# A change to a kernel

A Trainium2 kernel in raw Bass. Each change is traced through the code before it is run; then its result is given, and at the end why.

## The inputs

From the reference program:

~~~python
D_MODEL = 1024
BATCH = 1
SEQ = 512
DEPTH = 2
DEC_BATCH = 8
DEC_SEQ = 8
PAST_LEN = 2048
PAGE_SIZE = 128
N_A_LAYERS = DEPTH // 2
N_B_LAYERS = DEPTH - N_A_LAYERS
A_EXPAND = 128
A_HEADS = D_MODEL // A_EXPAND
A_DK = A_EXPAND
A_DV = D_MODEL // A_HEADS
A_CHUNK = 64
B_HEADS = 16
B_HEAD_DIM = D_MODEL // B_HEADS
Q_BLOCK = 128
D_FF = ((8 * D_MODEL // 3 + 255) // 256) * 256
RMS_EPS = 1e-6
MASK_VALUE = -1e30
MIN_F = 1e-30
kernel_name = 'hgrn2_fox_yoco_step'
F32 = jnp.float32
_drawn_inputs = setup_inputs
def setup_inputs(seed: int = 0) -> dict:
    key = jax.random.key(seed)
    ks = jax.random.split(key, 24)
    n_pages = PAST_LEN // PAGE_SIZE
    n_used = DEC_BATCH * n_pages
    n_pool = (5 * n_used + 3) // 4
    res = (2 * DEPTH) ** -0.5
    sd = D_MODEL ** -0.5
    def nrm(k, shape, s):
        return s * jax.random.normal(k, shape, F32)
    def gain(k, shape):
        return 1.0 + 0.05 * jax.random.normal(k, shape, F32)
    page_table = jax.random.permutation(ks[6], n_pool)[:n_used].reshape(DEC_BATCH, n_pages).astype(jnp.int32)
    return {
        'x_prompt': nrm(ks[0], (BATCH, SEQ, D_MODEL), 1.0),
        'x_sample': nrm(ks[1], (DEC_BATCH, DEC_SEQ, D_MODEL), 1.0),
        'state_hgrn': nrm(ks[2], (N_A_LAYERS, DEC_BATCH, A_HEADS, A_DK, A_DV), 0.5),
        'cache_k': nrm(ks[3], (n_pool, PAGE_SIZE, B_HEADS, B_HEAD_DIM), 1.0),
        'cache_v': nrm(ks[4], (n_pool, PAGE_SIZE, B_HEADS, B_HEAD_DIM), 1.0),
        'cache_logf': jax.nn.log_sigmoid(3.0 + jax.random.normal(ks[5], (n_pool, PAGE_SIZE, B_HEADS), F32)),
        'page_table': page_table,
        'a_norm': gain(ks[7], (N_A_LAYERS, D_MODEL)),
        'a_w_in': nrm(ks[8], (N_A_LAYERS, D_MODEL, 2 * A_HEADS * A_DK + 2 * A_HEADS * A_DV), sd),
        'a_lb': nrm(ks[9], (N_A_LAYERS, A_HEADS * A_DK), 0.5),
        'a_onorm': gain(ks[10], (N_A_LAYERS, A_DV)),
        'a_w_out': nrm(ks[11], (N_A_LAYERS, A_HEADS * A_DV, D_MODEL), sd * res),
        'kv_norm': gain(ks[12], (D_MODEL,)),
        'w_kvf': nrm(ks[13], (D_MODEL, 2 * B_HEADS * B_HEAD_DIM + B_HEADS), sd),
        'b_f': 3.0 + nrm(ks[14], (B_HEADS,), 0.1),
        'k_norm': gain(ks[15], (B_HEAD_DIM,)),
        'b_norm': gain(ks[16], (N_B_LAYERS, D_MODEL)),
        'b_wq': nrm(ks[17], (N_B_LAYERS, D_MODEL, B_HEADS * B_HEAD_DIM), sd),
        'q_norm': gain(ks[18], (N_B_LAYERS, B_HEAD_DIM)),
        'b_wo': nrm(ks[19], (N_B_LAYERS, B_HEADS * B_HEAD_DIM, D_MODEL), sd * res),
        'ffn_norm': gain(ks[20], (DEPTH, D_MODEL)),
        'w_gate_up': nrm(ks[21], (DEPTH, D_MODEL, 2 * D_FF), sd),
        'w_down': nrm(ks[22], (DEPTH, D_FF, D_MODEL), (D_FF ** -0.5) * res),
    }
def setup_inputs(seed=0):
    import zlib
    import numpy as np
    out = dict(_drawn_inputs(seed))
    spreads = {}
    factors = {'cache_logf': 2.934, 'a_onorm': 3.198, 'b_norm': 8.0, 'q_norm': 8.0}
    for name, (base, spread) in spreads.items():
        noise = np.random.default_rng([zlib.crc32(name.encode()), seed]).standard_normal(out[name].shape)
        drawn = base * np.exp(spread * noise) if base else spread * noise
        out[name] = __import__('jax').numpy.asarray(drawn.astype(out[name].dtype))
    for name, factor in factors.items():
        out[name] = (out[name] * factor).astype(out[name].dtype)
    return out
~~~

## The kernel

This version passes the check below. Parts that the changes do not touch are left out, as marked.

~~~python
from contextlib import ExitStack
import numpy as np
import concourse.bass as bass
from concourse import mybir
F32 = mybir.dt.float32
F32R = mybir.dt.float32r
I32 = mybir.dt.int32
ACT = mybir.ActivationFunctionType
ALU = mybir.AluOpType
AX = mybir.AxisListType
P = 128
D = 1024
KD = D // P
# ... lines 14 to 16 left out
T = SEQ + NS
# ... lines 18 to 91 left out
class FirstNorm:
    def __init__(self, k, st, gain, room):
        self.k, self.gain = k, gain
        flat, late = k.xT[:].rearrange("p k n -> p (k n)"), k.fh_plain[:, 2 * KD * T:2 * KD * T + 2 * D]
        late = late.rearrange("p (c f n) -> p c f n", c=2, f=KD)
        kept = flat[:, KD * T - 2 * D:].rearrange("p (f c n) -> p c f n", f=KD, c=2)
# ... lines 98 to 101 left out
        self.gainrow, self.junk = room[0:1, 0:D], room[:, D:3 * D].rearrange("p (a f n) -> p a f n", a=2, f=KD)
# ... lines 103 to 107 left out
        self.one, self.warm = room[0:1, 3 * D:3 * D + P], room[0:1, 3 * D + P:3 * D + P + 1]
# ... lines 109 to 212 left out
        bank = self.raw_bank(f)
# ... lines 214 to 228 left out
def hgrn_layer(k, gain, next_weights):
    nc, ps = k.nc, k.ps
    names = ("high", "low", "used", "evicted", "squashed", "floored", "keyed", "ones", "prefix", "suffix", "early", "late", "decayed", "even",
             "turned", "scored", "rowed", "keyrows", "picked", "attended", "placed", "masked", "read", "state", "advanced",
             "output", "squared", "meant", "logged", "rstd", "gain", "gated", "yhigh", "ylow", "consts", "sloaded", "pstored", "stored",
# ... lines 234 to 238 left out
    Q, F, V, G = range(UNITS)
# ... lines 240 to 243 left out
    with ExitStack() as st:
# ... lines 245 to 258 left out
        S, s0 = sb("S", [P, 4, P]), sb("s0", [P, NB, P])
# ... lines 260 to 269 left out
        xh, xl = k.fh[:, 0:KD, :], k.fh[:, KD:2 * KD, :]
# ... lines 271 to 274 left out
        with nc.Block() as block:
# ... lines 276 to 316 left out
            def _(pe):
# ... lines 318 to 337 left out
                def scores(h):
# ... lines 339 to 343 left out
                    if h > 0:
                        if turns[h] == 6:
                            pe.wait_ge(e["logged"], h)
# ... lines 347 to 407 left out
                def means(h):
                    pe.wait_ge(e["squared"], h + 1)
                    pe.wait_ge(e["advanced"], h + 1)
                    if h == H - 1:
                        pe.wait_ge(e["logged"], h)
# ... lines 413 to 454 left out
            def _(act):
# ... lines 456 to 508 left out
                def head_rstd(h):
                    rs = outs[h][1]
                    act.wait_ge(e["meant"], h + 1)
                    act.activation(halves(rs[:]), ps[:, 6:8, 0:HALF], ACT.Ln, bias=k.eps[:, 0:1]).then_inc(e["logged"], 1)
                    act.wait_ge(e["logged"], h + 1)
# ... lines 514 to 585 left out
            def _(dve):
                STEPS = LEVELS + 1
# ... lines 588 to 721 left out
class PastDecay:
# ... lines 723 to 739 left out
    def room(self, st, x_at):
        k = self.k
        flat = k.xT[:].rearrange("p k n -> p (k n)")
        self.gathered, self.neg = flat[:, 0:PAST], flat[:, PAST:2 * PAST]
# ... lines 744 to 757 left out
    def store_rows(self, sp):
        sp.wait_ge(self.high, 4)
        sp.wait_ge(self.low, 4)
        for part in range(2):
            sp.dma_start(self.k.neg_decay[:, part], self.parts[:, part].bitcast(F32)).then_inc(self.stored, 16)
# ... lines 763 to 865 left out
class Pages:
    HOMES = 13
    EARLY, IN_STREAM = 7, 4
    LAG = 20
    STEPS = NB * PAGES // 2
# ... lines 871 to 893 left out
    def load(self, sp, l, number=None):
        which, m = self.order[l]
        if number is None:
# ... lines 897 to 902 left out
def attention(k, kf, qf, vrows, oT, past, pages, row_stored, room):
    nc, ps = k.nc, k.ps
    e = {n: k.sem("at_" + n) for n in (
        "const", "fixed", "selected", "filled", "scored", "saved", "mx", "max", "exp", "sum", "inv", "queries", "tailed",
        "vnew", "mixed", "om", "newrows", "headed", "cleared")}
    u = {n: k.sem("pa_" + n) for n in (
        "const", "rounded", "ones", "qhigh", "khigh", "qlow", "klow", "rows", "scored", "max", "exp", "inv", "scaled", "mixed", "done")}
# ... lines 910 to 933 left out
    def enter_units(n):
        if unit_pair(n - 1) is not None:
# ... lines 936 to 995 left out
    vn, ptt, headrow = room[:, 0:D], room[:, D:D + P], room[0:2 * BH, D + P:D + 2 * P]
    pages.add([far[:, 0, :], far[:, 1, :], vrows[:, 4, :]])
    assert len(pages.homes) == pages.HOMES
    sample = lambda flat: flat.rearrange("p (j n) -> p j n", j=KD)[:, :, SEQ:T]
# ... lines 1000 to 1011 left out
    with nc.Block() as block:
        @block.sync
        def _(sp):
            AHEAD = pages.HOMES // 4 + 2
            def page(l):
                number = pages.number(sp, l)
                if l >= pages.HOMES:
# ... lines 1019 to 1021 left out
                    else:
                        sp.wait_ge(e["mixed"], m + 1)
# ... lines 1024 to 1031 left out
            def new_values(c):
                if c >= 1:
                    sp.wait_ge(e["mixed"], c * PAGES)
# ... lines 1035 to 1053 left out
            for part in range(2):
                sp.dma_start(rown[part * BH:(part + 1) * BH].bitcast(F32), k.neg_new[part].rearrange("(b r) n -> r b n", r=BH)
# ... lines 1056 to 1064 left out
            for n in range(LAST + AHEAD):
                b = (n - AHEAD + 1) // SEQ_STEPS + 1
                if (n - AHEAD + 1) % SEQ_STEPS == 0 and 2 <= b < NB:
                    row(b)
                j = (n - AHEAD - 3 - FIRST_UNIT) // PAIR_STEPS + 1
                if (n - AHEAD - 3 - FIRST_UNIT) % PAIR_STEPS == 0 and 1 <= j < KD:
                    unit_rows(j)
                for c in range(NB):
                    if n == (mixed_last[c - 1] + AHEAD if c else AHEAD):
# ... lines 1074 to 1080 left out
        def _(pe):
# ... lines 1082 to 1142 left out
            def mix(m):
# ... lines 1144 to 1159 left out
                mm.then_inc(e["mixed"], 1)
# ... lines 1161 to 1193 left out
            def unit_mix(t):
# ... lines 1195 to 1203 left out
                mm.then_inc(u["mixed"], 1)
            for n in range(LAST + 1):
# ... lines 1206 to 1209 left out
                if turned is not None and n < KSTEPS:
# ... lines 1211 to 1222 left out
                if t is not None:
                    unit_score(2 * t)
                    unit_score(2 * t + 1)
                if turned is not None and n >= KSTEPS:
# ... lines 1227 to 1232 left out
                if turned is not None:
# ... lines 1234 to 1237 left out
        def _(act):
# ... lines 1239 to 1262 left out
            def probability(c, g):
                n = ring["prob", c, g]
                act.wait_ge(e["filled"], n + 1)
                if c > 0:
                    act.wait_ge(e["mixed"], (c - 1) * PAGES + 4 * g + 4)
# ... lines 1268 to 1287 left out
            def unit_copy(w):
                n, x = width(w), ring["unit", w]
                act.wait_ge(e["filled"], x + 1)
                if w >= 2:
                    act.wait_ge(u["mixed"], w // 2)
                act.activation(upt[:, 0, 0:n], ring_bank(x)[:, 0:n], ACT.Copy).then_inc(copied["act"], 1)
            def output(j):
                act.wait_ge(u["mixed"], 4 * j + 4)
                act.activation(oT[:, j * T:j * T + SEQ], ps[:, OUT_BANK, :], ACT.Copy).then_inc(u["done"], 1)
            act.wait_ge(past.shifted, 128)
            for n in range(LAST + 1):
# ... lines 1299 to 1310 left out
                if turned is not None and n < KSTEPS:
# ... lines 1312 to 1316 left out
                if n >= KSTEPS:
# ... lines 1318 to 1320 left out
                    if turned is not None:
                        unit_copy(2 * turned)
                if t is not None:
# ... lines 1324 to 1345 left out
        def _(pool):
            raw, high, low = (r[:, 0:KD, :] for r in k.ring)
            pool.memset(room[:, 0:D + P], 0.0).then_inc(e["cleared"], 1)
# ... lines 1349 to 1370 left out
        def _(dve):
# ... lines 1372 to 1402 left out
            def probability(c, g):
                n = ring["prob", c, g]
                dve.wait_ge(e["filled"], n + 1)
                if c > 0:
                    dve.wait_ge(e["mixed"], (c - 1) * PAGES + 4 * g + 4)
                dve.tensor_copy(pp[:, 4 * g:4 * g + 4, :], ring_bank(n).rearrange("p (a n) -> p a n", a=4)
                                ).then_inc(copied["dve"], 1)
            def new_probabilities(c):
                n = ring["new", c]
                dve.wait_ge(e["filled"], n + 1)
                if c > 0:
                    dve.wait_ge(e["mixed"], c * PAGES)
# ... lines 1415 to 1424 left out
            def outputs(c):
                dve.wait_ge(e["inv"], c + 1)
                dve.wait_ge(e["mixed"], (c + 1) * PAGES)
# ... lines 1428 to 1449 left out
            def unit_copy(w):
                n, x = width(w), ring["unit", w]
                dve.wait_ge(e["filled"], x + 1)
                if w >= 2:
                    dve.wait_ge(u["mixed"], w // 2)
# ... lines 1455 to 1459 left out
            for n in range(LAST + 1):
# ... lines 1461 to 1471 left out
                if turned is not None and n < KSTEPS:
# ... lines 1473 to 1483 left out
                if turned is not None and n >= KSTEPS:
                    unit_copy(2 * turned + 1)
                if t is not None:
# ... lines 1487 to 1490 left out
                if t is not None:
# ... lines 1492 to 1500 left out
class Split:
    def __init__(self, k, oT, high, low):
        self.k, self.o, self.high, self.low = k, oT[:].rearrange("p (k n) -> p k n", n=T), high, low
        self.rounded, self.rest = k.sem("sr_high"), k.sem("sr_low")
# ... lines 1505 to 1507 left out
    def vector(self, dve):
        for f in range(KD):
            dve.wait_ge(self.rounded, f + 1)
            dve.tensor_tensor(self.low[:, f, :], self.o[:, f, :], self.high[:, f, :].bitcast(F32), ALU.subtract).then_inc(self.rest, 1)
A22, A11, S1, S3, A12, S2, S4 = range(7)
def fast_products():
    return ((A11, 0, 0), (S1, 1, 2), (S2, 4, 0), (A12, 2, 1), (S3, 5, 0), (S4, 3, 2), (A22, 6, 0))
def trunk(k, name, gains, layer, w_first, split=None, heads=None, ready=0, begun=0, small=None, spilled=False):
    nc, ps, gain = k.nc, k.ps, gains[f"ffn{layer}"]
    e = {n: k.sem(f"{name}_{n}") for n in (
        "weighed", "high", "low", "used", "freed", "streamed", "squared", "added", "summed", "logged", "rstd", "xhigh", "xlow",
        "gated", "silu", "scaled", "product", "parthigh", "partlow", "poollow", "multiplied", "taken", "snapped", "gained", "crossed",
        "combhigh", "comblow", "hhigh", "hlow", "folded")}
    loaded = [k.sem(f"{name}_loaded{s}") for s in range(2)]
    fetched, later = ([k.sem(f"{name}_{n}{s}") for s in range(2)] for n in ("fetched", "later"))
    summed_up = [k.sem(f"{name}_sums{s}") for s in range(2)]
    restored = [k.sem(f"{name}_restored{f}") for f in range(KD)] if spilled else []
    chunks = [(0, 4), (4, 10), (10, 16), (16, KF)]
    C = len(chunks)
    ROWS = KD // 2
    UNITS = [("o", f) for f in range(KD)]
    for c, (first, end) in enumerate(chunks):
        UNITS += [("g", i) for i in range(first + (1 if c else 0), end)]
        if c < C - 1:
            UNITS += [("g", end)]
        UNITS += [("d", c, j) for j in range(ROWS)]
    TAIL = len(UNITS)
    if heads:
        UNITS += [("f", 0)] + [(g, j) for g in "qkv" for j in range(KD)]
    N = len(UNITS)
    sources = {"o": (w_first, 0), "f": (k.w["w_kvf"], 2 * D), "q": (k.w["b_wq"][0], 0), "k": (k.w["w_kvf"], 0), "v": (k.w["w_kvf"], D)}
    sh, sl = k.fh[:, 0:KD, :], k.fh[:, KD:2 * KD, :]
    def kind(n):
        return UNITS[n][0] if 0 <= n < N else ""
    def width(n):
        return BH if kind(n) == "f" else P
    def plain(n):
        return n if n < KD else KD + n - TAIL
    def bank(n):
        return 2 * (plain(n) % 2)
    PRODUCTS = fast_products()
    fast = list(range(KD, TAIL))
# ... lines 1550 to 1556 stand in the diff
        return kind(n) == "d" and kind(n - 1) == "g" and chunk_of[UNITS[n - 1][1]] == UNITS[n][1]
    def downs(n):
        order = ((A11, 0, 0), (A12, 0, 1), (S1, 1, 0), (A22, 1, 1))
        return [order[x] for x in ((0, 2, 1, 3) if own(n) else (0, 1, 2, 3))]
    def block_at(n, pos):
        return PRODUCTS[pos][0] if kind(n) == "g" else downs(n)[pos][0]
    def steps(n):
        return len(PRODUCTS) if kind(n) == "g" else 4
    def closing(n, tile):
        return max(pos for pos in range(4) if downs(n)[pos][1] == tile)
    step_at = [(n - KD, pos) for n in fast for pos in range(steps(n))]
    STEPS = len(step_at)
    base = [step_at.index((m, 0)) for m in range(F)] + [STEPS]
    by_pool = [0]
    for m, _ in step_at:
        by_pool.append(by_pool[-1] + (kind(KD + m) == "d"))
    def fetches(m):
        return 16 * 4 * (m // 2 + 1)
    def gates_before(m, parity=None):
        return sum(kind(KD + x) == "g" and parity in (None, x % 2) for x in range(m + 1))
    def place(m, pos):
        return ps[:, BANKS[m % 2][PRODUCTS[pos][2]], 0:HALF]
    def pairs_of(n):
        if kind(n) == "g":
            return list(range(KD // 2))
        first, end = chunks[UNITS[n][1]]
        return list(range(first // 2, end // 2))
    def out_banks(n, tile):
        return DOWN_BANKS[tile][(n - KD) % 2]
    def mixed(n):
        return UNITS[n - 1][1] if kind(n - 1) == "g" else None
    take, snap = {}, {}
    for n in fast:
        m = n - KD
        if mixed(n) is not None:
            take[m - 1, 6] = len(take)
        if kind(n) == "d":
            for tile in sorted(range(2), key=lambda x: closing(n, x)):
                take[m, closing(n, tile)] = len(take)
            continue
        for pos in (4, 5):
            take[m, pos] = len(take)
        for pos in range(3):
            snap[m, pos] = len(snap)
    def last_take(m):
        return take[m, 6 if kind(KD + m) == "g" else 3]
    def wait_low(eng, s):
        if by_pool[s]:
            eng.wait_ge(e["poollow"], by_pool[s])
        if s > by_pool[s]:
            eng.wait_ge(e["partlow"], s - by_pool[s])
    def combined(t):
        return 3 * (t // 2) + t % 2
    def crossings(t):
        return 4 * (t // 2) + t % 2
    with ExitStack() as st:
        sb = lambda n, shape, dt=F32: k.sb(st, f"{name}_{n}", shape, dt)
        wraw, wh, wl = k.ring
        flat = lambda ap: ap.rearrange("p k n -> p (k n)")
        rings = [flat(wraw[:])] + [flat(r[:]) for r in k.ring_plain]
        if small is None:
            small = sb("small", [P, 7 * T])
            up = k.fh_plain[:, 21 * T:22 * T]
        else:
            up = small[:, 7 * T:8 * T]
        gate = ps[:, 4:6, 0:HALF]
        kept = small[:, 0:2 * T].rearrange("p (s a n) -> p s a n", s=2, a=2)
        sq, up = small[:, 0:2 * T].rearrange("p (a n) -> p a n", a=2), up.rearrange("p (a n) -> p a n", a=2)
        even = small[:, 2 * T:2 * T + 3 * HALF].rearrange("p (b n) -> p b n", b=3)
        odd = small[:, 2 * T + 3 * HALF:6 * T].rearrange("p (b n) -> p b n", b=5)
        rstd = small[:, 6 * T:7 * T]
        if heads:
            heads.room(st, nc.alloc_sbuf_tensor_at("ai_parts", [P, 4, T], F32R, offset=nc.sbuf_base - 4 * 7 * T))
            heads.past.room(st, k.xT_at)
        else:
            turned, copied, stored, ended = (k.sem("y_" + n) for n in ("turned", "copied", "stored", "ended"))
            rows = [r[:, 0:5 * SEQ].rearrange("p (c n) -> p c n", c=5) for r in (k.xh_plain, k.xl_plain)]
# ... lines 1634 to 1640 stand in the diff
            return most, more
        def combination(t, part, b):
            most, more = blocks_of(part)
            return most[:, b, t // 2, :] if b < 4 else more[:, b - 4, t // 2, :]
        def combinations(t, part, group):
            most, more = blocks_of(part)
            return (most[:, 0:2, t // 2, :], more[:, 0:3, t // 2, :], most[:, 2:4, t // 2, :])[group]
        def hidden(i, part):
            return k.fh[:, part * HRING + i % HRING, :]
        def entered(i):
            return (odd if i % 2 else even)[:, 0:2, :]
        def source(group):
            return (even[:, 0:3:2, :], odd[:, 2:5, :], odd[:, 0:2, :])[group]
        def groups(t):
            return (1, 2) if t % 2 else (0,)
        def part(tile, n):
            first = plain(n) % 2 * KD
            return tile[:, first:first + KD, 0:width(n)]
        def out(n):
            return ps[0:width(n), bank(n):bank(n) + 2, 0:HALF]
        def operand(m, which, count=1):
            w = len(pairs_of(KD + m)) * P
            tile = (4 * which if which < A12 else {A12: 16, S2: 38, S4: 60}[which]) if m % 2 == 0 else 22 + 4 * which + (6 if which >= A12 else 0)
            r, at = divmod(tile, KF)
            ap = rings[r][:, at * P:(at + 4 * count) * P].rearrange("p (x n) -> p x n", x=count)[:, :, 0:w]
            return ap if count > 1 else ap[:, 0, :].rearrange("p (q n) -> p q n", n=P)
        def slot(s, part):
            return slots[part][s % SLOTS][:, 0:len(pairs_of(KD + step_at[s][0])) * P].rearrange("p (q n) -> p q n", n=P)
        def mean_bank(r):
            return 4 if r else 6
        def turned_bank(f):
            return 0 if f == KD - 1 else 4
        with nc.Block() as block:
            @block.sync
            def _(sp):
                def load(n):
                    if n < ready:
                        return
                    w, first = sources[kind(n)]
                    i = UNITS[n][1]
                    if n >= TAIL and plain(n) < KD + 2:
                        wait_low(sp, base[F - 1])
                    elif n >= 2:
                        sp.wait_ge(e["low"], plain(n) - 1)
                    sp.dma_start(part(wraw, n), w.rearrange("(k p) n -> p k n", p=P)[:, :, first + i * P:first + i * P + width(n)]
                                 ).then_inc(loaded[plain(n) % 2], 16)
                def fetch(n):
# ... lines 1688 to 1692 left out
                    else:
                        wait_low(sp, base[m - 1])
# ... lines 1695 to 1724 left out
                        sp.wait_ge(copied, end)
                        sp.dma_start(y_prompt[:, :, cols], rows[first // 4][:, 0:4, at]).then_inc(stored, 16)
                        sp.dma_start(y_sample[:, cols], rows[first // 4][0:NS, 4, at]).then_inc(stored, 16)
                    sp.wait_ge(ended, 1)
                    sp.dma_start(y_sample[:, D - P:D], rows[1][0:NS, 4, SEQ - P:SEQ]).then_inc(stored, 16)
                    sp.wait_ge(stored, 96)
            @block.tensor
            def _(pe):
                def mean(r):
                    pe.wait_ge(e["added"], (KD - 1) * (r + 1))
                    if r > 0:
                        pe.wait_ge(e["product"], KF)
                    for a in range(2):
                        mm = pe.matmul(ps[:, mean_bank(r) + a, 0:HALF], k.mean[:], rstd[:, a * HALF:(a + 1) * HALF], start=True, stop=True)
                    mm.then_inc(e["summed"], 1)
                def unit(n):
                    if plain(n) >= 2:
                        pe.wait_ge(e["freed"], plain(n) - 1)
                    if TAIL <= n < TAIL + 2:
                        pe.wait_ge(e["taken"], last_take(F - 2 + n - TAIL) + 1)
                    pe.wait_ge(e["low"], plain(n) + 1)
                    high, low = (sh, sl) if kind(n) == "o" else (k.xh, k.xl)
                    first = plain(n) % 2 * KD
                    for t in range(begun if n == 0 else 0, KD):
                        if split and n == 0:
                            pe.wait_ge(split.rest, t + 1)
                        if n == TAIL:
                            pe.wait_ge(e["xlow"], t + 1)
                            if t == 5:
                                mean(1)
                        for i, (wt, ap) in enumerate(((wh, high), (wh, low), (wl, high))):
                            for a in range(2):
                                mm = pe.matmul(ps[0:width(n), bank(n) + a, 0:HALF], wt[:, first + t, 0:width(n)],
                                               ap[:, t, a * HALF:(a + 1) * HALF], start=t == 0 and i == 0, stop=t == KD - 1 and i == 2)
                    mm.then_inc(e["used"], 1)
                def banks_ready(n, pos):
                    m = n - KD
                    if pos == 0:
                        if m >= 2:
                            pe.wait_ge(e["taken"], last_take(m - 2) + 1)
                        else:
                            pe.wait_ge(e["freed"], KD - 1 + m)
                    if m == 0 and pos == 1:
                        pe.wait_ge(e["freed"], KD)
                    if kind(n) == "d":
                        if pos == min(x for x in range(4) if downs(n)[x][1] == 1):
                            pe.wait_ge(e["taken"], last_take(m - 1) + 1)
                        return
                    if kind(n - 1) == "d" and pos == (0 if m % 2 else 1):
                        pe.wait_ge(e["taken"], last_take(m - 1) + 1)
                    if pos in (2, 4, 5):
                        pe.wait_ge(e["snapped"], snap[m, {2: 0, 4: 2, 5: 1}[pos]] + 1)
                    if pos == 6:
                        pe.wait_ge(e["taken"], take[m, 4] + 1)
                def block_ready(n, pos):
                    s = base[n - KD] + pos
                    if kind(n) == "d":
                        pe.wait_ge(e["poollow"], by_pool[s + 1])
                    else:
                        pe.wait_ge(e["partlow"], s + 1 - by_pool[s + 1])
                    return [slots[i][s % SLOTS] for i in range(2)]
                def product(n, pos):
                    m, pairs = n - KD, pairs_of(n)
                    _, b, _ = PRODUCTS[pos]
                    banks_ready(n, pos)
                    high, low = block_ready(n, pos)
                    for t, q in enumerate(pairs):
                        if m == 0:
                            pe.wait_ge(e["comblow"], combined(2 * q) + (1 if b < 2 else 2 if b >= 4 else 3))
                        at = slice(t * P, (t + 1) * P)
                        for i, (wt, part) in enumerate(((high, 0), (high, 1), (low, 0))):
                            mm = pe.matmul(place(m, pos), wt[:, at], combination(2 * q, part, b), start=pos in (0, 1, 3) and t == 0 and i == 0,
                                           stop=t == len(pairs) - 1 and i == 2, skip_group_check=True)
                    mm.then_inc(e["multiplied"], 1)
                def down(n, pos):
                    pairs = pairs_of(n)
                    _, tile, x = downs(n)[pos]
                    opens = pos == min(y for y in range(4) if downs(n)[y][1] == tile)
                    closes = pos == closing(n, tile)
                    banks_ready(n, pos)
                    high, low = block_ready(n, pos)
                    first = out_banks(n, tile)
                    for t, q in enumerate(pairs):
                        i = 2 * q + x
                        if UNITS[n][2] == 0:
                            pe.wait_ge(e["hlow"], i + 1)
                        at = slice(t * P, (t + 1) * P)
                        for y, (wt, part) in enumerate(((high, 0), (high, 1), (low, 0))):
                            for a in range(2):
                                mm = pe.matmul(ps[:, first + a, 0:HALF], wt[:, at], hidden(i, part)[:, a * HALF:(a + 1) * HALF],
# ... lines 1815 to 1826 left out
                for n in range(N):
                    if n not in fast:
                        unit(n)
                    else:
                        for pos in range(steps(n)):
# ... lines 1832 to 1845 left out
            def _(act):
                def round_weights(n):
# ... lines 1848 to 1850 left out
                        act.sem_inc(e["high"], 1)
                        return
                    if n >= TAIL:
                        act.wait_ge(e["weighed"], n - TAIL + 1)
                    else:
                        act.wait_ge(loaded[n % 2], (n - ready) // 2 * 16 + 16)
                    if n == TAIL:
                        wait_low(act, STEPS)
                    elif n != TAIL + 1 and n >= 2:
                        act.wait_ge(e["used"], plain(n) - 1)
                    act.activation(part(wh, n), part(wraw, n), ACT.Copy).then_inc(e["high"], 1)
                def round_part(s):
                    if s >= STEPS:
                        return
                    m, pos = step_at[s]
                    which = block_at(KD + m, pos)
                    if s >= SLOTS:
                        act.wait_ge(e["multiplied"], s - SLOTS + 1)
                    if pos == 0:
                        act.wait_ge(fetched[m % 2], fetches(m))
                    if kind(KD + m) == "g":
                        gates = gates_before(m)
                        if which == A12:
                            act.wait_ge(later[m % 2], 16 * gates_before(m, m % 2))
                        if which in (S1, S3):
                            act.wait_ge(summed_up[m % 2], 16 * gates_before(m, m % 2))
                        if which in (S2, S4):
                            act.wait_ge(e["folded"], 2 * gates - (1 if which == S2 else 0))
                    act.activation(slot(s, 0), operand(m, which), ACT.Copy).then_inc(e["parthigh"], 1)
                def round_combinations(t):
                    act.wait_ge(e["crossed"], crossings(t) + (3 if t % 2 else 1))
                    for g in groups(t):
                        act.activation(combinations(t, 0, g), source(g), ACT.Copy).then_inc(e["combhigh"], 1)
                def round_hidden(i):
                    act.wait_ge(e["product"], i + 1)
                    if i >= HRING:
                        act.wait_ge(e["multiplied"], base[unit_at["d", chunk_of[i - HRING], ROWS - 1] - KD + 1])
                    act.activation(halves(hidden(i, 0)), entered(i), ACT.Copy).then_inc(e["hhigh"], 1)
                def stream(f):
                    act.wait_ge(e["streamed"], f + 1)
                    if f % 2 == 0 and f > 0:
# ... lines 1892 to 1899 stand in the diff
                        act.wait_ge(e["product"], KF)
                    if f % KD == 0:
                        act.activation(rstd[:], k.xT[:, 0, :], ACT.Square).then_inc(e["squared"], 1)
                        return
                    if f % KD >= 3 or f > KD:
                        act.wait_ge(e["added"], f // KD * (KD - 1) + max(f % KD - 2, 0))
                    act.activation(sq[:, f % 2, :], k.xT[:, f % KD, :], ACT.Square).then_inc(e["squared"], 1)
                def finished(n):
                    j = UNITS[n][2]
                    for a in range(2):
                        act.wait_ge(e["taken"], take[n - KD, closing(n, a)] + 1)
                        act.activation(k.xh[:, 2 * j + a, :], k.xT[:, 2 * j + a, :], ACT.Copy).then_inc(e["xhigh"], 1)
                    for a in range(2):
                        square(KD + 2 * j + a)
                def root(r):
                    act.wait_ge(e["summed"], r + 1)
                    act.activation(halves(rstd[:]), ps[:, mean_bank(r):mean_bank(r) + 2, 0:HALF], ACT.Ln, scale=1.0 / KD, bias=k.eps[:, 0:1]).then_inc(e["logged"], 1)
                    act.wait_ge(e["logged"], r + 1)
                    act.activation(rstd[:], rstd[:], ACT.Exp, scale=-0.5).then_inc(e["rstd"], 1)
                def snapshot(n, pos):
                    m, i = n - KD, UNITS[n][1]
                    dst = (kept[:, i % 2, 0, :], up[:, i % 2, :], kept[:, i % 2, 1, :])[pos]
                    if i > 1:
                        act.wait_ge(e["product"], i - 1)
                    elif pos == 0:
                        act.wait_ge(e["added"], KD - 1)
                    act.wait_ge(e["multiplied"], base[m] + pos + 1)
                    act.activation(dst, place(m, pos), ACT.Copy).then_inc(e["snapped"], 1)
                def silu(i):
                    act.wait_ge(e["gated"], i + 1)
                    act.activation(gate, gate, ACT.Silu).then_inc(e["silu"], 1)
                def copy_out(f):
                    act.wait_ge(turned, f + 1)
                    cols = slice(f % 4 * P, (f % 4 + 1) * P)
                    mm = act.activation(rows[f // 4][:, 0:4, cols], ps[:, turned_bank(f), :].rearrange("p (c n) -> p c n", c=4), ACT.Copy)
                    if f == KD - 1:
                        mm.then_inc(copied, 1)
                        act.wait_ge(copied, KD)
                        act.dma_start(k.out["y_prompt"].rearrange("b (c p) d -> p (b c) d", p=P)[:, :, D - P:D], rows[1][:, 0:4, cols]
                                      ).then_inc(stored, 16)
                        return
# ... lines 1941 to 1945 left out
                for n in range(N):
                    if kind(n) == "o":
# ... lines 1948 to 1952 left out
                        if n == KD - 1:
                            for s in range(1, AHEAD):
                                round_part(s)
                    elif n in fast:
                        for pos in range(steps(n)):
                            if kind(n) == "g" and pos < 3:
                                snapshot(n, pos)
                            round_part(base[n - KD] + pos + AHEAD)
                            if pos == 0 and mixed(n) is not None:
                                round_hidden(mixed(n))
# ... lines 1963 to 1987 left out
            def _(pool):
# ... lines 1989 to 1994 left out
                def low_block(n, pos):
                    s = base[n - KD] + pos
# ... lines 1997 to 2001 left out
                for n in range(N):
# ... lines 2003 to 2017 left out
                    pool.tensor_tensor(part(wl, n), part(wraw, n), part(wh, n).bitcast(F32), ALU.subtract).then_inc(e["low"], 1)
# ... lines 2019 to 2021 left out
            def _(dve):
                def weigh(n):
# ... lines 2024 to 2027 left out
                    dve.tensor_tensor(part(wraw, n), part(wraw, n), rows[:].unsqueeze(2).broadcast_to([P, KD, width(n)]), ALU.mult
                                      ).then_inc(e["weighed"], 1)
                def low_part(s):
                    if s >= STEPS or kind(KD + step_at[s][0]) == "d":
                        return
                    m, pos = step_at[s]
                    dve.wait_ge(e["parthigh"], s + 1)
                    dve.tensor_tensor(slot(s, 1), operand(m, PRODUCTS[pos][0]), slot(s, 0).bitcast(F32), ALU.subtract).then_inc(e["partlow"], 1)
                def fold(n, which):
                    if kind(n) != "g":
                        return
                    m = n - KD
                    if which == S2:
                        dve.wait_ge(summed_up[m % 2], 16 * gates_before(m, m % 2))
                        if m >= 2:
                            wait_low(dve, base[m - 1])
                    else:
                        dve.wait_ge(later[m % 2], 16 * gates_before(m, m % 2))
                        dve.wait_ge(e["folded"], 2 * gates_before(m) - 1)
                    dve.tensor_tensor(operand(m, which), operand(m, S1 if which == S2 else A12), operand(m, A11 if which == S2 else S2), ALU.add
                                      ).then_inc(e["folded"], 1)
# ... lines 2049 to 2071 left out
                def low_hidden(i):
                    dve.wait_ge(e["hhigh"], i + 1)
                    dve.tensor_tensor(halves(hidden(i, 1)), entered(i), halves(hidden(i, 0)).bitcast(F32), ALU.subtract).then_inc(e["hlow"], 1)
# ... lines 2075 to 2082 left out
                def residual(n, tile):
# ... lines 2084 to 2088 left out
                    dve.wait_ge(e["multiplied"], base[m] + pos + 1)
                    dve.tensor_tensor(x, x, ps[:, first:first + 2, 0:HALF], ALU.subtract).then_inc(e["taken"], 1)
                def second_up(n):
                    m, i = n - KD, UNITS[n][1]
                    dve.wait_ge(e["snapped"], snap[m, 1] + 1)
                    dve.wait_ge(e["multiplied"], base[m] + 5)
                    dve.tensor_tensor(up[:, i % 2, :], up[:, i % 2, :], place(m, 4), ALU.add).then_inc(e["taken"], 1)
                def gates(n):
                    m, i = n - KD, UNITS[n][1]
                    dve.wait_ge(e["snapped"], snap[m, 2] + 1)
                    dve.wait_ge(e["multiplied"], base[m] + 6)
                    if i > 0:
                        dve.wait_ge(e["scaled"], i)
                    dve.tensor_tensor(gate, kept[:, i % 2], ps[:, BANKS[m % 2][1]:BANKS[m % 2][1] + 2, 0:HALF], ALU.add).then_inc(e["taken"], 1)
                def gated(n):
                    m, i = n - KD, UNITS[n][1]
                    dve.wait_ge(e["taken"], take[m, 5] + 1)
                    if i == 0:
                        dve.wait_ge(e["rstd"], 1)
                    dve.tensor_tensor(gate, gate, halves(rstd[:]), ALU.mult).then_inc(e["gated"], 1)
                def scale_gate(i):
                    dve.wait_ge(e["silu"], i + 1)
                    dve.tensor_tensor(kept[:, i % 2], gate, halves(rstd[:]), ALU.mult).then_inc(e["scaled"], 1)
                def multiply(i, m):
                    dst = entered(i)
                    dve.wait_ge(e["scaled"], i + 1)
                    if i < 2:
                        dve.wait_ge(e["comblow"], combined(KD))
                    else:
                        dve.wait_ge(e["hlow"], i - 1)
                    dve.wait_ge(e["multiplied"], base[m + 1])
                    dve.tensor_tensor(dst[:, 0, :], kept[:, i % 2, 0, :], place(m, 6), ALU.mult).then_inc(e["taken"], 1)
                    dve.tensor_tensor(dst[:, 1, :], kept[:, i % 2, 1, :], up[:, i % 2, :], ALU.mult).then_inc(e["product"], 1)
                if split:
                    split.vector(dve)
                for n in range(N):
                    if kind(n) == "o":
                        if n == KD - 1:
                            low_part(0)
                        add(n)
                        cross(n)
                        for g in range(len(groups(n))):
                            low_combinations(n, g)
                        if n > 0:
                            accumulate(n)
# ... lines 2134 to 2142 stand in the diff
                                for tile in range(2):
                                    if pos == closing(n, tile):
                                        residual(n, tile)
                            elif pos == 4:
                                second_up(n)
                            elif pos == 5:
                                gates(n)
# ... lines 2150 to 2162 stand in the diff
                                        accumulate(KD + f)
                            if n == TAIL - 1 and pos in (1, 3):
                                weigh(TAIL + (pos - 1) // 2)
                            if kind(n) == "g" and pos == 6:
                                scale_gate(UNITS[n][1])
                        if heads and n == TAIL - 1:
                            for f in (KD - 2, KD - 1):
                                low(f)
                            for f in (KD - 2, KD - 1):
                                accumulate(KD + f)
                    else:
                        weigh(n + 2)
                        if n == TAIL:
                            dve.wait_ge(e["rstd"], 2)
                        heads.copy_out(dve, n - TAIL, out(n), rstd, e["used"], plain(n) + 1, e["freed"])
                        heads.vector(dve, n - TAIL)
                if heads:
                    for n in range(N, N + 3):
                        heads.vector(dve, n - TAIL)
                else:
                    dve.wait_ge(turned, KD)
                    dve.tensor_copy(rows[1][0:NS, 4, SEQ - P:SEQ], ps[0:NS, turned_bank(KD - 1) + 1, 0:P]).then_inc(ended, 1)
class AttentionInputs:
    def __init__(self, k, row_stored, past, pages):
        self.k, self.row_stored, self.past, self.pages = k, row_stored, past, pages
        fh, fl = k.fh_plain, k.fl_plain
        self.kf, self.qf = fh[:, 0:KD * T], fh[:, KD * T:2 * KD * T]
        self.vrows, self.krows = (fl[:, i * 5 * D:(i + 1) * 5 * D].rearrange("p (c n) -> p c n", c=5) for i in range(2))
        self.sq = fh[:, 2 * KD * T:2 * KD * T + 4 * T].rearrange("p (a n) -> p a n", a=4)
        self.z, self.v = fh[0:BH, 2 * KD * T + 4 * T:2 * KD * T + 5 * T], fl[:, 10 * D:10 * D + 2 * T].rearrange("p (a n) -> p a n", a=2)
        self.raw = fl[:, 10 * D + 2 * T:10 * D + 4 * T].rearrange("p (a n) -> p a n", a=2)
        self.ab, self.lf = self.v[0:BH, 0, :], self.v[0:BH, 1, :]
        self.c4 = k.fl[:].rearrange("p k n -> p (k n)")[0:BH, 5 * D:5 * D + 4 * SEQ].rearrange("p (s n) -> p s n", s=4)
        self.units = [("f", 0)] + [(g, j) for g in "qkv" for j in range(KD)]
        self.first_value, self.group = 1 + 2 * KD, 4
    def room(self, st, parts):
        k = self.k
        self.sqh, self.sql = parts[:, 0:2, :], parts[:, 2:4, :]
        self.e = {n: k.sem("ai_" + n) for n in (
            "copied", "vcopied", "squared", "summed", "logged", "rstd", "scaled", "keysturned", "keyrows", "valturned", "valrows",
            "consts", "ones", "averaged", "sqhigh", "sqlow", "fz", "fbias", "fabs", "fexp", "fln", "flog", "fturned", "frows", "fcum", "fc", "fstored", "cstored")}
# ... lines 2204 to 2210 left out
    def flat(self, n):
        which, j = self.units[n]
        return (self.qf if which == "q" else self.kf)[:, j * T:(j + 1) * T]
# ... lines 2214 to 2286 left out
    def tensor(self, pe, n):
        k, e, ps = self.k, self.e, self.k.ps
# ... lines 2289 to 2292 left out
        if self.head(n - 1):
            g = n - 2
            pe.wait_ge(e["sqlow"], g + 1)
            if g > 0:
                pe.wait_ge(e["logged"], g)
            else:
                pe.wait_ge(e["averaged"], 1)
            for i, part in enumerate((self.sqh, self.sql)):
                for a in range(2):
                    mm = pe.matmul(ps[:, 4 + a, 0:HALF], self.average[:], part[:, g % 2, a * HALF:(a + 1) * HALF],
# ... lines 2303 to 2337 left out
        if 0 <= j < KD:
# ... lines 2339 to 2343 left out
            else:
                pe.wait_ge(e["logged"], 2 * KD)
            turn(self.flat(1 + KD + j), self.key_bank(j), e["keysturned"])
    def scalar(self, act, n):
        k, e, ps, sq, c4 = self.k, self.e, self.k.ps, self.sq, self.c4
# ... lines 2349 to 2358 left out
        if self.head(n - 1):
# ... lines 2360 to 2363 left out
            act.activation(halves(sq[:, g % self.group, :]), ps[:, 4:6, 0:HALF], ACT.Ln, bias=k.eps[:, 0:1]).then_inc(e["logged"], 1)
            if g % self.group == self.group - 1:
                act.wait_ge(e["logged"], g + 1)
                for i in range(self.group):
                    act.activation(sq[:, i, :], sq[:, i, :], ACT.Exp, scale=-0.5).then_inc(e["rstd"], 1)
        if self.head(n):
# ... lines 2370 to 2373 left out
            act.activation(self.raw[:, g % 2, :], self.flat(n), ACT.Square).then_inc(e["squared"], 1)
# ... lines 2375 to 2395 left out
    def copy_out(self, dve, n, out, rstd, used, count, freed):
# ... lines 2397 to 2407 left out
        else:
            dve.tensor_tensor(halves(self.flat(n)), out, halves(rstd[:]), ALU.mult).then_inc(e["copied"], 1)
            dve.wait_ge(e["copied"], n)
        dve.sem_inc(freed, 1)
    def vector(self, dve, n):
        k, e, ps, c4 = self.k, self.e, self.k.ps, self.c4
# ... lines 2414 to 2433 left out
        if self.head(last) and (last - 1) % self.group == self.group - 1:
            for i in range(last - self.group + 1, last + 1):
                gain = k.qn8 if self.units[i][0] == "q" else k.kn
                dve.wait_ge(e["rstd"], i)
                dve.scalar_tensor_tensor(self.flat(i), self.flat(i), gain[:, 0:1], self.sq[:, (i - 1) % self.group, :], ALU.mult, ALU.mult
# ... lines 2439 to 2457 left out
def program(nc, a, outs):
    with ExitStack() as stack:
# ... lines 2460 to 2463 left out
        k.ps = stack.enter_context(nc.psum_tensor("ps", [P, 8, 512], F32))
# ... lines 2465 to 2491 left out
        blocks = lambda flat, n: [flat[:, i * D:(i + 1) * D] for i in range(n)]
        with ExitStack() as wide:
            k.fh, k.fh_plain = k.both(wide, "f_h", [P, KF, T])
# ... lines 2495 to 2515 left out
        with ExitStack() as wide:
            k.fh = k.sb(wide, "f2_h", [P, KF, T], F32R)
# ... lines 2518 to 2522 left out
            trunk(k, "t1", gains, 1, a["b_wo"][0], split=Split(k, oT, k.fh[:, 0:KD, :], k.fh[:, KD:2 * KD, :]), ready=2, small=small, spilled=True)
# ... lines 2524 to 2539 left out
~~~

## The check

Each version is built for the chip and then run in the instruction-level simulator with its race detector on. The run must end, and the outputs must be finite and agree with the reference within bounds. A version can fail by a data race, a semaphore race, a deadlock, NaN or inf, wrong values, a read of memory that it has not written, or a refusal by the build. The simulator fills memory that was never written with NaN and refuses most reads of bytes that still belong to an earlier tile.

## Change 1, to the kernel above

~~~diff
--- before.py
+++ after.py
@@ -1550,7 +1550,7 @@
     F = len(fast)
     BANKS = ((0, 1, 2), (3, 6, 7))
     DOWN_BANKS = ((0, 6), (2, 2))
-    SLOTS, AHEAD, HRING = 5, 3, 8
+    SLOTS, AHEAD, LEAD, HRING = 7, 5, 4, 8
     chunk_of = {i: c for c, (first, end) in enumerate(chunks) for i in range(first, end)}
     unit_at = {u: n for n, u in enumerate(UNITS)}
     def own(n):
@@ -1634,7 +1634,9 @@
         flat_l = flat(k.fl[:])
         XQ = KD // 2
         rest = 2 * 3 * XQ * HALF
-        slots = [[flat_l[:, rest + (part * SLOTS + s) * 4 * P:rest + (part * SLOTS + s + 1) * 4 * P] for s in range(SLOTS)] for part in range(2)]
+        room = [flat_l[:, rest + i * 4 * P:rest + (i + 1) * 4 * P] for i in range(10)]
+        room += [flat(k.fh[:])[:, 2 * HRING * T + i * 4 * P:2 * HRING * T + (i + 1) * 4 * P] for i in range(4)]
+        slots = [room[part::2] for part in range(2)]
         def blocks_of(part):
             most = flat((k.xh, k.xl)[part][:]).rearrange("p (b q n) -> p b q n", b=4, q=XQ)
             more = flat_l[:, part * 3 * XQ * HALF:(part + 1) * 3 * XQ * HALF].rearrange("p (b q n) -> p b q n", b=3, q=XQ)
@@ -1892,8 +1894,8 @@
                         act.wait_ge(e["comblow"], combined(f))
                     act.activation((odd if f % 2 else even)[:, 0:2, :], halves(k.xT[:, f, :]), ACT.Copy, scale=gain[:, f:f + 1]
                                    ).then_inc(e["gained"], 1)
+                    round_combinations(f)
                     square(f)
-                    round_combinations(f)
                 def square(f):
                     if f == KD:
                         act.wait_ge(e["scaled"], KF)
@@ -2134,9 +2136,14 @@
                         if n == KD - 1:
                             low_part(1)
                             fold(KD, S2)
+                            low_part(2)
+                            low_part(3)
+                            fold(KD, S4)
                     elif n in fast:
                         last = heads and n > TAIL - ROWS
                         for pos in range(steps(n)):
+                            if pos == steps(n) - 3:
+                                fold(n + 1, S2)
                             if pos == 0 and mixed(n) is not None:
                                 multiply(mixed(n), n - 1 - KD)
                             if kind(n) == "d":
@@ -2150,13 +2157,11 @@
                                 gated(n)
                             if last and pos in (1, 2):
                                 low(2 * UNITS[n][2] - 3 + pos)
-                            low_part(base[n - KD] + pos + 2)
-                            if pos == 1:
-                                fold(n, S4)
-                                if mixed(n) is not None:
-                                    low_hidden(mixed(n))
-                            if pos == steps(n) - 2:
-                                fold(n + 1, S2)
+                            low_part(base[n - KD] + pos + LEAD)
+                            if pos == 1 and mixed(n) is not None:
+                                low_hidden(mixed(n))
+                            if pos == steps(n) - 1:
+                                fold(n + 1, S4)
                             if last and pos == 3:
                                 for f in (2 * UNITS[n][2] - 2, 2 * UNITS[n][2] - 1):
                                     if f > 0:
~~~

### Trace

1. The diff, hunk by hunk.
 - Constants: `SLOTS` 5→7, `AHEAD` 3→5, new `LEAD` 4 (the low part used `pos + 2`), `HRING` stays 8.
 - Slots: ten rooms of 512 elements in `flat_l` from `rest`, plus four in `k.fh` from `2 * HRING * T`; `room[part::2]` gives high and low.
 - `stream`: `round_combinations(f)` now precedes `square(f)` on ACT.
 - DVE at `n == KD - 1`: adds `low_part(2)`, `low_part(3)`, `fold(KD, S4)`.
 - DVE in the fast loop: `fold(n + 1, S2)` moves to the start of pos `steps(n) - 3`; `fold(n, S4)` at pos 1 becomes `fold(n + 1, S4)` at the last pos; `low_part` leads by 4.

2. Bounds. T = 576, HALF = 288. `rest` = 2·3·4·288 = 6912. The fl rooms end at 6912 + 5120 = 12032, the same end as the old 2·5·512. The fh rooms start at 16·576 = 9216 and end at 11264, of 22·576 = 12672. 14 rooms give 7 per part: s%7 = 5 uses rooms 10 and 11, s%7 = 6 uses 12 and 13. All are disjoint.

3. Who else owns fh 9216..11264? `hidden` reaches index 8 + 7 = 15, ending at 9216. `sh` and `sl` are planes 0..15. `up`, when `small` is None, is 21T..22T, from 12096. `FirstNorm`'s `late` is exactly 16T..16T + 2048, but it belongs to the earlier norm. In t1 `small` spans at least 8T and cannot fit in a 6T tail. Omitted lines that might use the tail cannot be judged.

4. The heads: `self.sq` is 16T..20T and does overlap the new rooms. Is its first write after the last slot read? The first printed write is `act.activation(halves(sq[...]), ps[:, 4:6, 0:HALF], ACT.Ln...)`, whose PSUM input comes from the PE matmuls in `heads.tensor`, on head units that follow TAIL. The Trainium skill's TensorE page says matmuls start and complete in program order, so every product reading a slot is complete before that PSUM result. The slot's ACT, DVE and Pool writers precede those products through `parthigh` and `partlow`/`poollow`. `z` begins at 20T = 11520, past 11264. The overlap is ordered.

5. Slot reuse. `round_part(s)` waits `e["multiplied"], s - SLOTS + 1`: s = 7 waits for 1, so step 0 is done; s = 20 waits for 14, so step 13, the same slot, is done. The low writer waits `parthigh` s + 1, which follows that wait. PE step s − 7 itself waited for its low. Both halves are covered.

6. The first trip. ACT at n = 7 issues rounds 1..4 (`range(1, AHEAD)`); step 0 then issues round 5. The blocks are A11, S1, S2, A12, S3, S4, A22. DVE runs `low_part(0)`, then 1, fold S2, 2, 3, fold S4. Round 2 (S2) needs folded 1, given after `low_part(1)`, which needs only round 1. Round 5 (S4) needs folded 2; DVE's `low_part(3)` needs round 3, issued earlier. `low_part(4)` at DVE step 0 needs round 4, issued before the loop. No cycle. `later[0]` and `summed_up[0]` are DMA events whose issuing lines are left out.

7. Do the first folds trample weights still in use? S2 of m = 0 is tile 38, ring 1 offset 16; S4 is tile 60, ring 2 offset 16. The "o" weights fill offsets 0..15, so both are clear. For m = 1, S2 is tile 48, ring 2 offset 4, and S4 tile 52, offset 8, inside `wl`. That fold is now at pos 4 of m = 0 rather than pos 5. DVE has by then passed `low_combinations` and its own `second_up`-side work of earlier steps; low parts for step 7 and on need slots freed by PE steps. Concretely, `low_part(7)` at DVE pos 3 waits for round 7, which waits `multiplied` 1, so PE finished step 0, after all "o" units in order. The fold is therefore behind every read of `wl`.

8. A middle gate m followed by a gate. ACT pos 4 rounds base[m+1] + 2, S2, needing folded 2·gates − 1; DVE folds it at the start of pos 4, ahead of `second_up`. ACT pos 5 rounds A12; pos 6 rounds S3; pos 0 of m + 1 rounds base + 5, S4, and DVE folded S4 at pos 6 of m. DVE `low_part` at pos 6 is base[m+1] + 3, rounded at ACT pos 5. Each DVE `low_part` wait looks to an earlier ACT step.

9. A four-step "d" before a gate. ACT pos 1 rounds the next S2; DVE folds at pos 1, before `residual`. DVE pos 0 takes low base + 4, rounded one step back. ACT pos 3 rounds pos 4, S3; pos 0 of the gate rounds S4, folded at DVE pos 3. Round base[m] of the next unit is issued at step base[m] − 5, the last pos of the unit before "d"; the fetch's printed `wait_low(sp, base[m - 1])` asks only for lower steps, whose rounds are already queued on ACT. Pool's d lows need those earlier rounds too.

10. Operand reuse: S2 for m + 1 waits `wait_low(dve, base[m])`, so unit m − 1, its buffer's last user, has finished its lows; those followed the ACT reads. S4 is later on the same queue. `fold(n, S4)` also waits `folded`, 2·gates − 1, and `later`. Counts stay S2, S4, S2, S4. `fold` of a "d", a head unit or N returns at once.

11. DVE waits on PE ahead of `low_hidden`. In the own d the order is tile 0 x 0, tile 1 x 0, tile 0 x 1, tile 1 x 1, so the fresh odd hidden row is first needed at pos 2, and `low_hidden` is at pos 1. In a later-chunk d, the mixed row belongs to the next chunk, so `residual` at pos 1 does not need it. No knot there.

12. `stream`: rounding f waits `crossed`; DVE's `cross(f)` has only `gained` printed before it on ACT. Then `square(f)` waits `added` f − 2 (f = 7: 5), from accumulates of earlier units. For f = 3: `added` 1, given by accumulate(1). DVE's `accumulate(f)` follows `low_combinations`, which want `combhigh`, now issued sooner. `square` still reads `xT` and writes `sq`, separate from `even`/`odd`. `kept` over `sq` is held by `added` KD − 1 in `snapshot`.

13. Weighing. Types and shapes are unchanged: fh and fl are both float32r views, 512 columns, matmul operands in SBUF. The riskiest new access is the slot pair in fh under the heads' `sq`, closed by the PE-fed `Ln`. The residual risk is the unprinted issue points of `later` and the sums, and unprinted uses of the fh tail. The forecast is a pass.

Verdict before the run: it passes the check (chance of passing: 80 in 100).

### Result

The version failed with a data race.

~~~text
PsumBankConflict: PSUM bank conflict (core 0): PE WRITE(ps) and the earlier Activation READ(ps) both use PSUM bank 7, partitions 0-31, and nothing orders them: the earlier instruction is Activation instruction #284 and engine PE is only synchronized with Activation instructions through #282.
Prior Instruction I-10853 : ACT Activation wait:S[t0_summed]>=1 out=[dt.float32@t0_small_set+3456:[[4032, 128], [1, 576]]] in=[dt.float32@ps_set+3072:[[4096, 128], [512, 2], [1, 288]], dt.float32@eps_set:[[1, 128], [1, 1]], 0.125, 0] func=ActivationFunctionType.Ln  update:S[t0_logged]++1
Current Instruction I-6017 :  PE Matmult wait:S[t0_partlow]>=9 out=[dt.float32@ps_set+3584:[[4096, 128], [1, 288]]] in=[dt.float32r@xh_set+1152:[[4608, 128], [1, 288]], dt.float32r@f_l_set+7936:[[12672, 128], [1, 128]]] start_tensor_calc=True stop_tensor_calc=False tile_size=(128, 128) tile_position=(0, 0) 
~~~

## Trying a fix

PE's matmul waits `t0_partlow` for 9, so it is step 8: m = 1, pos 1. `place` gives BANKS[1][2] = 7 (offset 3584 = 7 · 512). The earlier party is `root(0)`'s `Ln`, Activation #284, reading banks 6 and 7 from `mean_bank(0)`; PE knows Activation only through #282. Formerly `low_part(8)` came at pos 6 of m = 0, likely behind `gated`, which waits `rstd` 1 and hence the `Ln`. `pos + LEAD` with 4 issues it at pos 4, so `partlow` 9 no longer implies that read. `banks_ready` has no wait of its own for it. The repair must order PE's first product in banks 6 and 7 after `logged` 1. Waiting there keeps the longer lead; step 10, the first in bank 6, follows.

~~~diff
--- before.py
+++ after.py
@@ -1769,4 +1769,6 @@
                     if m == 0 and pos == 1:
                         pe.wait_ge(e["freed"], KD)
+                    if m == 1 and pos == 1:
+                        pe.wait_ge(e["logged"], 1)
                     if kind(n) == "d":
                         if pos == min(x for x in range(4) if downs(n)[x][1] == 1):
~~~

The `Ln` increments `logged` on completion, so its reads of banks 6 and 7 end before step 8 writes. No deadlock should arise: the failing run had already executed that `Ln` before step 8, so it needs nothing from that step. The second increment of `logged` follows `mean(1)`, later on PE, so the count is unambiguous. The other printed bank waits are explicit. The remaining risk is a second ordering lost through the longer lead, or a left-out use of the fh tail. Chance of passing: 80 in 100.

The patched version passed the check.

The pass confirms that the `logged` wait orders bank 7 and adds no deadlock in the simulator; the patched version was not run on a chip. It cures the fault and keeps both leads; PE holds step 8, and what follows it on its queue, until the `Ln` is complete. No hunk was tested alone. `gated(n)` is printed directly after `gates(n)`, at pos 5, so the former `low_part(8)`, at pos 6, did follow it.

## Why change 1 failed

The deciding rule is in the message and the Trainium skill's PSUM page: two engines on one bank and quadrant must be ordered. On a chip an overlap raises `PSUM_COLLISION`, and a matmul that is early enough overwrites the mean before the `Ln` reads it (not run).

Nothing in `banks_ready` ordered the two. What protected them was `dve.wait_ge(e["rstd"], 1)` in the first unit's `gated`, called at pos 5 ahead of that position's `low_part`. It was meant for DVE's operand, and PE inherited it through `partlow`. `AHEAD` 5 also moved `round_part(8)`, for which `low_part(8)` waits, from pos 5 to pos 3 of m = 0 on ACT. Whether that round formerly came behind the `Ln` as well cannot be read, because the call of `root(0)` is left out.

The trace in hindsight. Step 4 used a PSUM result for ordering, but no step checked which engines share a PSUM bank. Step 5 checked slot reuse, and step 7 used `low_part(7)` at pos 3, but only to protect weights. None asked what else the later issue of the low parts had been ordering for PE. Steps 6 and 8 counted ACT and DVE waits as if data readiness were all that `partlow` carried.

With a lead of 2, steps 7 and 8 fell behind `gated`; with 4, only steps 9 and later do. Setting `place(1, 1)` beside `mean_bank(0)` leaves no printed wait between them.

Step 7 also names `second_up`-side work of earlier steps as passed, but at m = 0 the first `second_up` is at pos 4, after the fold. Step 12 leans on what `cross(f)` and `low_combinations` wait for, though their bodies are not printed. It also says that `square` writes `sq`, but at f = 0 and f = KD the square goes to `rstd`. Step 13's choice of riskiest access was wrong: the patched version passes with the slots in fh unchanged.

To carry over. When a change issues a producer earlier on its queue, list the waits it now overtakes, such as `rstd` in `gated`, and check whether the consumer relied on them for ordering on PSUM banks as well as for its operands.
